# A change to a kernel

A Trainium2 kernel in raw Bass. Each change is traced through the code before it is run; then its result is given, and at the end why.

## The inputs

From the reference program:

~~~python
D_MODEL = 1024
BATCH = 1
SEQ = 512
DEPTH = 1
DEC_BATCH = 8
DEC_SEQ = 8
PAST_LEN = 4096
PAGE_SIZE = 128
D_MIX = D_MODEL
D_HGRN = D_MIX // 2
HGRN_HEADS = 4
HGRN_DK = D_HGRN // HGRN_HEADS
HGRN_DV = D_HGRN // HGRN_HEADS
HGRN_CHUNK = 32
D_SSM = D_MIX - D_HGRN
SSM_GROUP = 16
SSM_GROUPS = D_SSM // SSM_GROUP
SSM_STATE = 64
D_IN = 4 * D_HGRN + D_SSM
MOE_GROUPS = 4
MOE_PER_GROUP = 8
MOE_TOP_K = 2
D_EXPERT = D_MODEL // 4
EPS = 1e-6
DT_MIN = 1e-3
DT_MAX = 1e-1
MAX_REAL = -1e-4
kernel_name = 'hybrid_hgrn2_s5_hmoe_step'
~~~

The reference program's inputs, by name, type and shape:

~~~text
x_prompt: float32 [1, 512, 1024]
x_sample: float32 [8, 8, 1024]
c_prompt: float32 [1, 1024]
c_sample: float32 [8, 1024]
state_hgrn: float32 [1, 8, 4, 128, 128]
state_ssm_re: float32 [1, 8, 32, 64]
state_ssm_im: float32 [1, 8, 32, 64]
hgrn_lb_logits: float32 [2, 512]
w_ada: float32 [1, 1024, 6144]
b_ada: float32 [1, 6144]
norm_mix: float32 [1, 1024]
w_in: float32 [1, 1024, 2560]
hgrn_norm: float32 [1, 512]
ssm_a_re: float32 [1, 32, 64]
ssm_a_im: float32 [1, 32, 64]
ssm_log_dt: float32 [1, 32, 64]
ssm_b_re: float32 [1, 32, 64, 16]
ssm_b_im: float32 [1, 32, 64, 16]
ssm_c_re: float32 [1, 32, 16, 64]
ssm_c_im: float32 [1, 32, 16, 64]
ssm_d: float32 [1, 32, 16]
ssm_w_glu: float32 [1, 512, 512]
ssm_b_glu: float32 [1, 512]
ssm_norm: float32 [1, 512]
w_out: float32 [1, 1024, 1024]
norm_ffn: float32 [1, 1024]
moe_w_group: float32 [1, 1024, 4]
moe_b_group: float32 [1, 4]
moe_w_router: float32 [1, 4, 1024, 8]
moe_b_router: float32 [1, 4, 8]
moe_w_gate: float32 [1, 4, 8, 1024, 256]
moe_w_up: float32 [1, 4, 8, 1024, 256]
moe_w_down: float32 [1, 4, 8, 256, 1024]
w_ada_final: float32 [1024, 2048]
b_ada_final: float32 [2048]
norm_final: float32 [1024]
~~~

## The kernel

This version passes the check below. Parts that the changes do not touch are left out, as marked.

~~~python
from contextlib import ExitStack
import concourse.bass as bass
from concourse import mybir
F32 = mybir.dt.float32
U32 = mybir.dt.uint32
I32 = mybir.dt.int32
ALU = mybir.AluOpType
ACT = mybir.ActivationFunctionType
AX = mybir.AxisListType.X
PI = 3.141592653589793
def decoder_step(nc, a, o):
    P = 128
    D = a["x_prompt"].shape[2]
    TP = a["x_prompt"].shape[1]
    NB, TS = a["x_sample"].shape[0], a["x_sample"].shape[1]
    NS = NB * TS
    NT = TP + NS
    PT = TP // P
    TILES = PT + 1
    ROWS = [P] * PT + [NS]
    C9 = 1 + NB
    KC = D // P
    H = a["state_hgrn"].shape[2]
    DH = H * P
    CH = 32
    NCH = TP // CH
    G, NP = a["ssm_a_re"].shape[1:]
    GH = a["ssm_d"].shape[2]
    NPAIR = G // 2
    SF = G * GH // P
    L = 8
    NC = NT // L
    PC = TP // L
    NG, NE = a["moe_w_gate"].shape[1:3]
    E = NG * NE
    DE = a["moe_w_gate"].shape[4]
    EPS = 1e-6
    with ExitStack() as ctx:
        def sem(name):
            return ctx.enter_context(nc.semaphore(name))
        SLOT = KC * 512
        SLOTS = 6
        total = 53200
        sb = ctx.enter_context(nc.sbuf_tensor("sb", [P, total], F32))
        top = [SLOTS * SLOT]
        def take(n):
            top[0] += n
            assert top[0] <= total, top[0]
            return top[0] - n
        def at(off, n, rows=P):
            return sb[0:rows, off:off + n]
        def v2(off, n1, n2, rows=P):
            return at(off, n1 * n2, rows).rearrange("p (a b) -> p a b", a=n1)
        def v3(off, n1, n2, n3, rows=P):
            return at(off, n1 * n2 * n3, rows).rearrange("p (a b c) -> p a b c", a=n1, b=n2)
        slot = [at(k * SLOT, SLOT) for k in range(SLOTS)]
        EXT = 4 * SLOT
        MIXT = take(KC * NT)
        mixT = v2(MIXT, KC, NT)
        MAIN = take(0)
        F_, Q_, U_ = take(H * NT), take(H * NT), take(H * NT)
        V_, G_ = take(TILES * DH), take(TILES * DH)
        HT = take(KC * NT)
# ... lines 64 to 70 left out
        MASKP = take(P)
# ... lines 72 to 74 left out
        BIAS = take(512)
# ... lines 76 to 79 left out
        PARAMS = 80
        PROW = MIXT + 3904 + NT
# ... lines 82 to 90 left out
        oml = at(take(H), H)
        OV = top[0]
        Pw = [v2(take((L + 1) * NPAIR), L + 1, NPAIR) for _ in range(2)]
        BB = [v2(take(NPAIR * GH), NPAIR, GH) for _ in range(2)]
        CT = [v2(take(NPAIR * GH), NPAIR, GH) for _ in range(2)]
        X0 = [v2(take(NB * NPAIR), NB, NPAIR) for _ in range(2)]
        fin = [v2(take(C9 * NPAIR), C9, NPAIR) for _ in range(2)]
        PT_ = take(NPAIR * 24)
# ... lines 99 to 104 left out
        before = maskP
# ... lines 106 to 117 left out
        def rtile(n_):
            o_rt[0] += n_
            assert o_rt[0] <= rt + 600
            return o_rt[0] - n_
        RT = {}
# ... lines 123 to 135 left out
        R_ = EXT + TILES * D
        R = [v2(R_ + k * NPAIR * PC, NPAIR, PC) for k in range(2)]
# ... lines 138 to 144 left out
        AB = [v3(V_ + 1024 * k, 4, L, 2 * GH) for k in range(2)]
        Bl = [v3(V_ + 2048 + 1024 * k, 4, 2, P) for k in range(2)]
        qraw = at(V_ + 4096, NT)
        cmask = at(EXT + 4480, NT)
        CA = [v3(EXT + 1152 * k, 4, L + 1, 2 * GH) for k in range(2)]
# ... lines 150 to 152 left out
        Z_ = [v2(MIXT + 2304 + 256 * k, 4, PC) for k in range(2)]
# ... lines 154 to 159 left out
        Sr = [v2(EXT + 2560 + 512 * k, H, P) for k in range(3)]
        mtok = [at(EXT + 4096 + 512 * k, DH) for k in range(2)]
        TMP = EXT + 5120
        cum, d1, d2, Ex, Kh = [at(TMP + NT * k, NT) for k in range(5)]
        S0 = [v3(off, 4, H, P) for off in (TMP, OV)]
        Vm = v2(HT, 4, DH)
        sq1 = at(TMP + 2880, P)
        y2 = v2(HT, SF, NT)
        sqy = v2(HT + 2304, SF, NT)
        rsy = at(V_, NT)
        x = v2(MAIN, TILES, D)
        acc = v2(MAIN + TILES * D, TILES, D)
        g1b = v2(MAIN + TILES * D, 2, D)
        g2b = v2(MAIN + 2 * TILES * D, 2, D)
        sfb = v2(MAIN + 2 * TILES * D + 2 * D, 2, D)
        cfb = v2(MAIN + 2 * TILES * D + 4 * D, 2, D)
        xn2 = [at(MAIN + TILES * D + 2 * D + D * k, D) for k in range(2)]
        gffn = at(MAIN + TILES * D + 4 * D, D)
        B2b, A2b = sfb, cfb
        XG = MAIN + TILES * D
        xg = [at(XG + D * k, D) for k in range(2)]
        xT = [v2(XG + 2 * D + D * k, KC, P) for k in range(2)]
        yb = [at(MIXT + D * k, D) for k in range(2)]
        y1 = [at(D * t, D) for t in range(TILES)]
        h2T = mixT
        sg = [at(ROWS8 + 256 * k, DE) for k in range(2)]
# ... lines 186 to 188 left out
        ps = [ctx.enter_context(nc.psum_tensor(f"ps{k}", [P, 512], F32)) for k in range(8)]
        w_ada, w_fin, w_in = a["w_ada"][0], a["w_ada_final"], a["w_in"][0]
        def cols(w, j):
            return w.rearrange("(p c) n -> p c n", c=KC)[:, :, j * 512:(j + 1) * 512]
        PROJ = ["u", "f", "q", "i", "g"]
        WCOL = {"q": 0, "f": 1, "i": 2, "g": 3, "u": 4}
        ADA = [(v, h) for v in (0, 1) for h in (0, 1)]
        ADA2 = [(v, h) for v in (2, 3, 4, 5, 6, 7) for h in (0, 1)]
        ADA_S5, ADA_HGRN, ADA_ROUTER = ADA2[:6], ADA2[6:8], ADA2[8:]
        def ada_cols(v, h):
            return cols(w_ada, 2 * v + h) if v < 6 else cols(w_fin, 2 * (v - 6) + h)
# ... lines 200 to 205 left out
        GLU_PIECE = len(pieces)
# ... lines 207 to 209 left out
        N0 = len(pieces)
        assert N0 % 4 == 0
        h2_sem = [sem(f"h2_rows_out{k}") for k in range(2)]
        fin_in = [sem(f"y_rows_in{t}") for t in range(TILES)]
        landed = [sem(f"piece_landed{k}") for k in range(SLOTS)]
        SMALL = 4
        def u_offset(r, q, s):
            return uT[32 * q:32 * q + 32, r, :].rearrange("p (c a s) -> p s a c", a=2, s=4)[:, s]
        S = {n: sem(n) for n in (
            "y0_scaled", "gated", "identity", "bias_in", "fin_stored", "bc_g2", "q_ready", "cmask", "oml", "s5_ca", "ada_stored", "bc_g1", "bc_h2", "bc_fin",
            "c_in", "prm_in", "x_in", "bc_in", "small_in", "const", "const_step",
            "ada_mm", "ada_out", "csig", "cact", "ssq", "ms", "rms", "xn_ready",
            "tr_h", "h_dve", "h_act", "mod1", "act_step", "dve_step",
            "prm_exp", "prm_dve", "bc_tr", "bc_out", "proj_mm", "proj_act", "proj_dve",
            "s5_mat", "s5_tr", "s5_trout", "s5_T", "s5_Tout", "s5_U", "s5_W", "s5_X", "s5_Y", "s5_Yout", "s5_gin", "s5_g",
            "s5_fintr", "s5_finout",
            "lf", "cum_ready", "e_ready", "hprep", "kh_tr", "kh_out",
            "sc_mm", "sc_mask", "o_mm", "u_mm", "s_upd", "o_sq", "o_ms", "o_rms", "o_norm", "mix_tr", "mix_out",
            "s0_in", "vm_ready", "s0_new", "s0_out", "us_mm", "hs_out", "mod3", "ss_init", "s5_D", "s5_Up", "iota", "late_in",
# ... lines 229 to 247 left out
        ada_dram = nc.dram_tensor("conditioning_rows", [8, 1, D], F32, kind="Internal").ap()
        ada_tok = nc.dram_tensor("conditioning_of_tokens", [8, NB, TS, D], F32, kind="Internal").ap()
        h2_dram = nc.dram_tensor("h2_rows", [NT, D], F32, kind="Internal").ap()
        y_dram = nc.dram_tensor("y_rows", [2 * NT, D], F32, kind="Internal").ap()
        tab_dram = nc.dram_tensor("token_of_row", [P * E, 1], I32, kind="Internal").ap()
        NOWHERE = 1 << 20
        block = ctx.enter_context(nc.Block())
        def store_rows(eng, v, done):
            q = 32 * (v % 4)
            eng.dma_start(ada_dram[v], rows8[q:q + 1, v // 4, :]).then_inc(done, 16)
            eng.dma_start(ada_tok[v], sb[q + 1:q + C9, ROWS8 + D * (v // 4):ROWS8 + D * (v // 4 + 1)].unsqueeze(1)
                          .to_broadcast([NB, TS, D])).then_inc(done, 16)
        def token_rows(eng, v, dst, done):
            eng.dma_start(dst[:, 0, :], ada_dram[v].to_broadcast([P, D])).then_inc(done, 16)
            eng.dma_start(dst[0:NS, 1, :], ada_tok[v].rearrange("b t d -> (b t) d")).then_inc(done, 16)
        @block.sync
        def _(sp):
# ... lines 265 to 267 left out
            def expert_piece(i, k):
                half, kind = divmod(k, 3)
                for b in range(2):
                    e = i * 4 + (2 * half + (kind if kind < 2 else b))
                    src = (gsrc, usrc)[b] if kind < 2 else dsrc
                    src = src[bass.ds(e, 1)].rearrange("o p n -> (o p) n")
                    sp.dma_start(slot[k][:, b * SLOT // 2:(b + 1) * SLOT // 2], src).then_inc(landed[k], 16)
            sp.dma_start(c9[0:1, :], a["c_prompt"]).then_inc(S["c_in"], 16)
            sp.dma_start(sb[1:C9, C9IN:C9IN + D], a["c_sample"]).then_inc(S["c_in"], 16)
            for n in range(N0):
                if n == 1:
                    sp.wait_ge(S["bias_in"], 32)
                    sp.wait_ge(S["prm_in"], 16 * 7)
                if n >= 4:
# ... lines 282 to 285 left out
                else:
                    dst, src = slot[n % 4].rearrange("p (c n) -> p c n", c=KC), pieces[n]
                sp.dma_start(dst, src).then_inc(landed[n % 4], 16)
                if n == 1:
                    for t in range(TILES):
                        src = a["x_prompt"][0, t * P:(t + 1) * P, :] if t < PT else a["x_sample"].rearrange("b t d -> (b t) d")
                        sp.dma_start(xin[0:ROWS[t], t, :], src).then_inc(S["x_in"], 16)
                if n == GLU_PIECE + 2:
                    sp.wait_ge(S["hs_out"], 16)
# ... lines 295 to 301 left out
            def more_pieces(units):
                with sp.Fori(1, E // 4) as i:
                    for k in range(6):
                        if k in (2, 5):
                            sp.wait_ge(S["y_mm"], i * 4 * units + 2 * units * (k // 3 - 1))
                        else:
                            sp.wait_ge(S["gu_mm"], i * 4 * units + units * ((0, 1, 0, 2, 3)[k] - 3))
                        expert_piece(i, k)
            sp.wait_ge(S["ada_out"], 20)
            for v in (6, 7):
                store_rows(sp, v, S["fin_stored"])
            sp.wait_ge(S["fin_stored"], 16 * 4)
            sp.wait_ge(S["xn2_ready"], TILES)
            token_rows(sp, 6, sfb, S["bc_fin"])
# ... lines 316 to 323 left out
        def _(pool):
            n = [0]
            def step(ins):
                n[0] += 1
                ins.then_inc(S["const_step"], 1)
                pool.wait_ge(S["const_step"], n[0])
            pool.memset(ss, 1.0).then_inc(S["ss_init"], 1)
            step(pool.memset(ident, 0.0))
            pool.affine_select(out=ident, in_=ident, compare_op=ALU.not_equal, fill=1.0, base=0,
                               pattern=[[-1, P]], channel_multiplier=1).then_inc(S["identity"], 1)
            pool.wait_ge(S["identity"], 1)
            step(pool.memset(ones, 1.0))
            step(pool.memset(maskP, 1.0))
# ... lines 337 to 354 left out
            step(pool.memset(cmask[:, 0:TP:CH], 0.0))
            pool.memset(cmask[:, TP:NT:TS], 0.0).then_inc(S["cmask"], 1)
            pool.wait_ge(S["cmask"], 1)
            for r in range(SF):
                if r == 0:
# ... lines 360 to 363 left out
                    for q in range(4):
                        ins = pool.tensor_copy(Um[32 * s:32 * s + 32, q], u_offset(r, q, s))
                ins.then_inc(S["s5_Up"], 1)
                pool.wait_ge(S["s5_Up"], r + 1)
                if r == 1:
                    for m in range(H):
                        pool.wait_ge(S["proj_act"], 9 + m)
                        pool.tensor_tensor(qT[:, m, :], qT[:, m, :], qraw, ALU.mult).then_inc(S["q_ready"], 1)
                        pool.wait_ge(S["q_ready"], m + 1)
            pool.wait_ge(S["late_in"], 16 * (2 + NG))
            step(pool.iota(iota_i.bitcast(mybir.dt.int32), pattern=[[1, E]], base=0, channel_multiplier=0))
            pool.tensor_copy(iota, iota_i.bitcast(mybir.dt.int32)).then_inc(S["iota"], 1)
            pool.tensor_copy(wrc[:, :, 0:NG], wgrp)
            for g in range(NG):
                ins = pool.tensor_copy(wrc[:, :, NG + NE * g:NG + NE * (g + 1)], wrt[:, g])
            ins.then_inc(S["iota"], 1)
            step(pool.iota(tokid.bitcast(I32), pattern=[[P, TILES]], base=0, channel_multiplier=1))
            pool.tensor_copy(pcol, tokid.bitcast(I32)[:, 0:1]).then_inc(S["rowid"], 1)
            step(pool.iota(xix.bitcast(I32), pattern=[[0, E]], base=NOWHERE, channel_multiplier=0))
            pool.dma_start(tab_dram.rearrange("(p e) o -> p (e o)", e=E), xix.bitcast(I32)).then_inc(S["tab0"], 16)
            pool.wait_ge(S["sc_mask"], TILES)
            step(pool.memset(before, 1.0))
            pool.affine_select(out=before, in_=before, compare_op=ALU.is_gt, fill=0.0, base=0,
                               pattern=[[1, P]], channel_multiplier=-1).then_inc(S["before"], 1)
            pool.wait_ge(S["ada_out"], 16)
            for v in (2, 3, 4, 5):
                store_rows(pool, v, S["ada_stored"])
            pool.wait_ge(S["flag"], 1)
            dense = pool.value_load(flag[0:1, :].bitcast(I32), min_val=0, max_val=1)
            with pool.If(dense > 0):
                pool.wait_ge(S["tab0"], 16)
            with pool.Else():
                def at_rows(t_ap):
                    return bass.IndirectOffsetOnAxis(ap=t_ap.bitcast(U32), axis=0)
                pool.wait_ge(S["pos"], 2)
                pool.wait_ge(S["tab0"], 16)
                for t in range(TILES):
                    for k in range(2):
                        pool.indirect_dma_start(out=tab_dram, out_offset=at_rows(pos[k][0:ROWS[t], t:t + 1]),
                                                in_=tokid[0:ROWS[t], t:t + 1].bitcast(I32), in_offset=None,
                                                bounds_check=P * E - 1, oob_is_err=False).then_inc(S["tab_set"], 16)
                pool.wait_ge(S["tab_set"], 16 * 2 * TILES)
                pool.dma_start(xix.bitcast(I32), tab_dram.rearrange("(p e) o -> p (e o)", e=E)).then_inc(S["ix_in"], 16)
                pool.wait_ge(S["h2_dve"], TILES)
                pool.wait_ge(S["tr2"], 2 * TILES)
                for k in range(2):
                    ins = pool.memset(xg[k], 0.0)
                ins.then_inc(S["xg_init"], 1)
                pool.wait_ge(S["xg_init"], 1)
                pool.wait_ge(S["ix_in"], 16)
                pool.wait_ge(h2_sem[0], 16 * 3)
                pool.wait_ge(h2_sem[1], 16 * 2)
                def gather(e):
                    pool.indirect_dma_start(out=xg[e % 2], out_offset=None, in_=h2_dram,
                                            in_offset=at_rows(xix[:, e:e + 1]), bounds_check=NT - 1,
                                            oob_is_err=False).then_inc(S[f"xg{e % 2}"], 16)
                gather(0)
                gather(1)
                pool.wait_ge(S["pos"], 5)
                for e in range(-2, E):
                    if e + 4 < E:
# ... lines 425 to 441 left out
        def _(act):
            n = [0]
            def step(ins):
                n[0] += 1
                ins.then_inc(S["act_step"], 1)
                act.wait_ge(S["act_step"], n[0])
            def load_rows(r0, n_, src):
                act.dma_start(sb[r0:r0 + n_, prow_off:prow_off + P], src).then_inc(S["prm_in"], 16)
            prow_off = PROW
            load_rows(0, 8, a["hgrn_lb_logits"].rearrange("l (h p) -> (l h) p", p=P))
# ... lines 452 to 455 left out
            act.dma_start(sb[64:80, prow_off:prow_off + P].rearrange("p (s q) -> p s q", s=4),
                          a["ssm_d"][0].rearrange("(r g) h -> r (g h)", g=2).unsqueeze(1)
                          .to_broadcast([NPAIR, 4, 2 * GH])).then_inc(S["prm_in"], 16)
            act.dma_start(bias16[0:12, :], a["b_ada"].rearrange("l (j n) -> (l j) n", n=512)).then_inc(S["bias_in"], 16)
            act.dma_start(sb[12:16, BIAS:BIAS + 512],
                          a["b_ada_final"].rearrange("(j n) -> j n", n=512)).then_inc(S["bias_in"], 16)
            act.wait_ge(S["c_in"], 32)
            act.activation(c9s, c9, ACT.Sigmoid).then_inc(S["csig"], 1)
# ... lines 464 to 467 left out
            for k, name in enumerate(("ssm_c_re", "ssm_c_im")):
                src = a[name][0].rearrange("(r g) h p -> r h g p", g=2)
                for half in range(2):
                    for g in range(2):
                        act.dma_start(crow[:, 2 * k + half, g * NP:(g + 1) * NP],
                                      src[8 * half:8 * half + 8, :, g, :]).then_inc(S["bc_in"], 16)
            for k, name in enumerate(("state_ssm_re", "state_ssm_im")):
                act.dma_start(xrow[:, k, :], a[name][0].rearrange("b (r g) p -> (b r) (g p)", g=2)).then_inc(S["bc_in"], 16)
# ... lines 476 to 479 left out
            def ada_wait():
                ada_n[0] += 1
                act.wait_ge(S["ada_mm"], ada_n[0])
                return ps[(ada_n[0] - 1) % 2]
            b = ada_wait()
            act.copy(cT, b[:, 0:KC * C9].rearrange("p (c r) -> p c r", c=KC)).then_inc(S["ada_out"], 1)
            b = ada_wait()
            act.copy(prm, b[:, 0:PARAMS]).then_inc(S["ada_out"], 1)
            act.wait_ge(S["ada_out"], 2)
            act.activation(par[0], prm[:, 48:64], ACT.Exp).then_inc(S["prm_exp"], 1)
            act.wait_ge(S["prm_dve"], 1)
            act.activation(par[2], par[1], ACT.Exp).then_inc(S["prm_exp"], 1)
            act.activation(par[3], par[1], ACT.Exp, scale=float(L)).then_inc(S["prm_exp"], 1)
            act.activation(lb, par[4][:, 0:H], ACT.Exp).then_inc(S["prm_exp"], 1)
            act.activation(oml, par[4][:, H:2 * H], ACT.Exp).then_inc(S["prm_exp"], 1)
            act.wait_ge(S["prm_dve"], 2)
            act.activation(par[5], par[6], ACT.Sin).then_inc(S["prm_exp"], 1)
            act.activation(par[7], par[8], ACT.Sin).then_inc(S["prm_exp"], 1)
            def ada_row(v, h):
                bank = ada_wait()
                r = 32 * (v % 4)
                act.copy(rows8[r:r + C9, v // 4, h * 512:(h + 1) * 512], bank[r:r + C9, :]).then_inc(S["ada_out"], 1)
            def ada_col(v):
                bank = ada_wait()
                act.copy(adaT[:, v], bank[:, 0:KC * C9].rearrange("p (c r) -> p c r", c=KC)).then_inc(S["ada_out"], 1)
            for v, h in ADA:
                ada_row(v, h)
# ... lines 507 to 525 left out
            def proj_cols(unit):
# ... lines 527 to 532 left out
                if unit >= 8:
                    if unit > 8:
                        act.wait_ge(S["q_ready"], unit - 8)
                    act.activation(qraw[:, 0:TP], b0[:, :], ACT.Copy, scale=float(P) ** -0.5)
                    ins = act.activation(qraw[:, TP:NT], b1[:, 0:NS], ACT.Copy, scale=float(P) ** -0.5)
                ins.then_inc(S["proj_act"], 1)
            def proj_rows(unit):
                t, r = (unit - 12) % TILES, ROWS[(unit - 12) % TILES]
                act.wait_ge(S["proj_mm"], unit + 1)
                act.activation((V if unit < 17 else Gt)[0:r, t, :], ps[4 + unit % 4][0:r, :],
                               ACT.Copy if unit < 17 else ACT.Sigmoid).then_inc(S["proj_act"], 1)
# ... lines 544 to 552 left out
            def beside_s5(j):
                for w in beside[j]:
                    ada_row(*w) if j >= 4 else proj_cols(w)
# ... lines 556 to 591 left out
            for h in range(H):
                if h >= 1:
                    act.wait_ge(S["hprep"], h)
                act.wait_ge(S["oml"], 1)
                act.activation(d1, fT[:, h, :], ACT.Ln, scale=oml[:, h:h + 1], bias=lb[:, h:h + 1]).then_inc(S["lf"], 1)
                act.wait_ge(S["cum_ready"], h + 1)
                act.activation(Ex, cum, ACT.Exp).then_inc(S["e_ready"], 1)
# ... lines 599 to 606 left out
                act.copy(KhT[:, 0:PT, h * P:(h + 1) * P], ps[2][:, :].rearrange("p (t n) -> p t n", t=PT))
                act.copy(KhT[0:NS, PT, h * P:(h + 1) * P], ps[3][0:NS, 0:P]).then_inc(S["kh_out"], 1)
            proj_rows(21)
            act.wait_ge(S["hprep"], H)
            act.wait_ge(S["kh_tr"], H)
            def load_s0(half):
                act.dma_start(S0[half].rearrange("k b h v -> k (b h) v"),
                              a["state_hgrn"][0, 4 * half:4 * half + 4].rearrange("b h k v -> k (b h) v"))\
                   .then_inc(S["s0_in"], 16)
# ... lines 616 to 642 left out
                k2 += per[t]
                act.wait_ge(S["mix_tr"], t + 1)
                act.copy(mixT[:, 0:H, t * P:t * P + r], ps[3].rearrange("p (c t) -> p c t", c=H)[:, :, 0:r])\
                   .then_inc(S["mix_out"], 1)
            act.wait_ge(S["s0_out"], 32)
            act.dma_start(gfin, a["norm_final"].unsqueeze(0).to_broadcast([P, D])).then_inc(S["late_in"], 16)
            act.dma_start(wgrp, a["moe_w_group"][0].rearrange("(p c) g -> p c g", c=KC)).then_inc(S["late_in"], 16)
            for g in range(NG):
                act.dma_start(wrt[:, g], a["moe_w_router"][0, g].rearrange("(p c) e -> p c e", c=KC)).then_inc(S["late_in"], 16)
            for m in range(SF):
                act.wait_ge(S["glu_mm"], m + 1)
                act.activation(y2[:, m, 0:TP], ps[2 + 2 * (m % 2)][:, :], ACT.Sigmoid, bias=prm[:, 8 + m:9 + m])
                act.activation(y2[:, m, TP:NT], ps[3 + 2 * (m % 2)][:, 0:NS], ACT.Sigmoid, bias=prm[:, 8 + m:9 + m])\
                   .then_inc(S["glu_sig"], 1)
            act.wait_ge(S["glu_rt"], 1)
            act.activation(rsy, rsy, ACT.Sqrt).then_inc(S["glu_rt"], 1)
            act.wait_ge(S["glu_mix"], 1)
            act.wait_ge(S["ada_stored"], 128)
            token_rows(act, 2, g1b, S["bc_g1"])
            for t in range(TILES):
                src = a["x_prompt"][0, t * P:(t + 1) * P, :] if t < PT else a["x_sample"].rearrange("b t d -> (b t) d")
                act.dma_start(x[0:ROWS[t], t, :], src).then_inc(S["xr_in"], 16)
            act.dma_start(gffn, a["norm_ffn"].to_broadcast([P, D])).then_inc(S["gffn_in"], 16)
            token_rows(act, 4, A2b, S["bc_h2"])
            token_rows(act, 3, B2b, S["bc_h2"])
            token_rows(act, 5, g2b, S["bc_g2"])
            def late_row(v, h):
                act.wait_ge(S["ada_mm"], 17 + 2 * (v - 6) + h)
                r = 32 * (v % 4)
                act.copy(rows8[r:r + C9, v // 4, h * 512:(h + 1) * 512], ps[2 + h][r:r + C9, :]).then_inc(S["ada_out"], 1)
            for t in range(TILES):
                r = ROWS[t]
                act.wait_ge(S["x2"], t + 1)
                act.activation(xn2[t % 2][0:r, :], x[0:r, t, :], ACT.Square, accum_out=ss[0:r, t:t + 1])\
                   .then_inc(S["x2_sq"], 1)
                act.wait_ge(S["x2_ms"], t + 1)
                act.activation(rs[0:r, t:t + 1], ss[0:r, t:t + 1], ACT.Sqrt).then_inc(S["x2_rt"], 1)
                act.wait_ge(S["xn2_ready"], t + 1)
                act.dma_start(h2_dram[t * P:t * P + r, :], xn2[t % 2][0:r, :]).then_inc(h2_sem[t % 2], 16)
                if t == PT:
                    for v, h in ADA_ROUTER[:2]:
# ... lines 684 to 694 left out
            act.activation(RT["e1"], RT["dv"], ACT.Exp).then_inc(S["rt_exp2"], 1)
            act.wait_ge(S["fin_stored"], 64)
            act.wait_ge(S["ada_stored"], 128)
            act.wait_ge(S["flag"], 1)
            dense = act.value_load(flag[0:1, :].bitcast(I32), min_val=0, max_val=1)
# ... lines 700 to 702 left out
                    def gate_sigmoid(k):
                        r = ROWS[k % TILES]
                        act.wait_ge(S["gu_mm"], base + (k + 1))
                        act.activation(sg[k % 2][0:r, :], ps[k % 2][0:r, 0:DE], ACT.Sigmoid).then_inc(S["g_sig"], 1)
# ... lines 707 to 714 left out
            with act.Else():
                def turned(base, k):
                    act.wait_ge(S["xt_mm"], 2 * base + 2 * k + 2)
                    act.copy(xT[k % 2][:, 4:KC, :].rearrange("p c t -> p (c t)"), ps[1][:, :]).then_inc(S["xt_act"], 1)
                def gates(base, k):
                    act.wait_ge(S["gu_mm"], base + (k + 1))
                    act.activation(sg[k % 2], ps[2 + k % 2][:, 0:DE], ACT.Sigmoid).then_inc(S["g_sig"], 1)
# ... lines 722 to 743 left out
                for t in range(TILES):
                    r = ROWS[t]
                    act.wait_ge(fin_in[t], 32)
                    act.activation(acc[0:r, t, :], acc[0:r, t, :], ACT.Copy, scale=RT["w0"][0:r, t:t + 1])\
                        .then_inc(S["y0_scaled"], 1)
            for t in range(TILES):
                act.wait_ge(S["x3"], t + 1)
# ... lines 751 to 761 left out
        def _(dve):
            n = [0]
            def link(ins):
                n[0] += 1
                ins.then_inc(S["dve_step"], 1)
                dve.wait_ge(S["dve_step"], n[0])
            def tt(out, x0, x1, op):
                return dve.tensor_tensor(out, x0, x1, op)
            def cprod(t, ar, ai, br, bi):
                tt(t[0], ar, br, ALU.mult)
                tt(t[1], ai, bi, ALU.mult)
                tt(t[2], ar, bi, ALU.mult)
                link(tt(t[3], ai, br, ALU.mult))
            dve.wait_ge(S["csig"], 1)
            tt(c9, c9, c9s, ALU.mult).then_inc(S["cact"], 1)
            a_im = prm[:, 32:48]
            dve.wait_ge(S["ada_out"], 2)
            dve.tensor_scalar(par[9], prm[:, 16:32], -1e-4, None, ALU.min)
            link(tt(par[11][:, 0:H], prm[:, 0:H], prm[:, H:2 * H], ALU.max))
# ... lines 781 to 785 left out
            MAGIC = 12582912.0
# ... lines 787 to 794 left out
            LIM = 3.1415925
# ... lines 796 to 801 left out
            dve.tensor_scalar(noml, lb, -1.0, None, ALU.add)
            dve.tensor_scalar(oml, lb, -1.0, 1.0, ALU.mult, ALU.add).then_inc(S["oml"], 1)
            dve.memset(Pw[0][:, 0, :], 1.0)
            dve.memset(Pw[1][:, 0, :], 0.0)
# ... lines 806 to 867 left out
            def powers(X, r1, r2, idx, count, by):
                m_ = [at(t_, count * NPAIR).rearrange("p (j r) -> p j r", r=NPAIR) for t_ in tq]
                b_ = [z.unsqueeze(1).to_broadcast([P, count, NPAIR]) for z in by]
                cprod(m_, X[0][:, r1:r1 + count, :], X[1][:, r1:r1 + count, :], b_[0], b_[1])
                tt(X[0][:, idx:idx + count, :], m_[0], m_[1], ALU.subtract)
                link(tt(X[1][:, idx:idx + count, :], m_[2], m_[3], ALU.add))
# ... lines 874 to 879 left out
            RT_ = [z.rearrange("p r c -> p c r") for z in R]
# ... lines 881 to 926 left out
            for r in range(SF):
# ... lines 928 to 942 left out
                W = [ps[2 + k][:, 0:4 * NC].rearrange("p (q c) -> p q c", q=4) for k in range(2)]
# ... lines 944 to 977 left out
                link(tt(y, y, at(tq[1], NT), ALU.mult))
            dve.wait_ge(S["cmask"], 1)
            dve.wait_ge(S["q_ready"], H)
            for h in range(H):
                dve.wait_ge(S["lf"], h + 1)
# ... lines 983 to 1005 left out
            def mask(t):
                r = ROWS[t]
                dve.wait_ge(S["sc_mm"], t + 1)
                if t >= 2:
                    dve.wait_ge(S["o_mm"], t - 1)
                mk = (maskP if t < PT else maskS).unsqueeze(1).to_broadcast([r, H, r])
                tt(sT[t % 2][0:r, :, 0:r], ps[2][0:r, :].rearrange("p (h t) -> p h t", h=H)[:, :, 0:r], mk, ALU.mult)\
                    .then_inc(S["sc_mask"], 1)
            def norm_o(t):
# ... lines 1015 to 1021 left out
                for h in range(H):
                    hs = slice(h * P, (h + 1) * P)
                    ins = dve.scalar_tensor_tensor(out=mtok[t % 2][0:r, hs], in0=ps[4 + t % 2][0:r, hs], scalar=rs[0:r, h:h + 1],
                                                   in1=Gt[0:r, t, hs], op0=ALU.mult, op1=ALU.mult)
                ins.then_inc(S["o_norm"], 1)
            mask(0)
            for t in range(PT):
# ... lines 1029 to 1069 left out
            dve.wait_ge(S["glu_ss"], 1)
            dve.tensor_scalar(rsy[:, 0:TP], ps[6][:, :], 1.0 / DH, EPS, ALU.mult, ALU.add)
            dve.tensor_scalar(rsy[:, TP:NT], ps[7][:, 0:NS], 1.0 / DH, EPS, ALU.mult, ALU.add).then_inc(S["glu_rt"], 1)
            dve.wait_ge(S["glu_rt"], 2)
            link(dve.reciprocal(rsy, rsy))
            for m in range(SF):
                ins = dve.scalar_tensor_tensor(out=mixT[:, H + m, :], in0=y2[:, m, :], scalar=prm[:, 12 + m:13 + m], in1=rsy,
                                               op0=ALU.mult, op1=ALU.mult)
            ins.then_inc(S["glu_mix"], 1)
            dve.wait_ge(S["bc_h2"], 64)
            dve.wait_ge(S["bc_g1"], 32)
            dve.wait_ge(S["late_in"], 16 * (2 + NG))
            dve.wait_ge(S["xr_in"], 16 * TILES)
            dve.wait_ge(S["gffn_in"], 16)
            dve.scalar_tensor_tensor(out=A2b[:, 0, :], in0=A2b[:, 0, :], scalar=1.0, in1=gffn, op0=ALU.add, op1=ALU.mult)
            link(dve.scalar_tensor_tensor(out=A2b[0:NS, 1, :], in0=A2b[0:NS, 1, :], scalar=1.0, in1=gffn[0:NS, :],
                                          op0=ALU.add, op1=ALU.mult))
            def copy_turned(t):
                r = ROWS[t]
                dve.wait_ge(S["tr2"], 2 * t + 1)
                dve.tensor_copy(h2T[:, 0:4, t * P:t * P + r], ps[4 + 2 * (t % 2)].rearrange("p (c t) -> p c t", c=4)[:, :, 0:r])\
                    .then_inc(S["h2_dve"], 1)
            for t in range(TILES):
                r, kind = ROWS[t], int(t == PT)
                dve.wait_ge(S["wo_mm"], t + 1)
                if t >= 2:
                    dve.wait_ge(S["tr2"], 2 * (t - 1))
                    dve.wait_ge(h2_sem[t % 2], 16 * (t // 2))
                tmp = xn2[t % 2][0:r, :]
                for j in range(2):
                    js = slice(512 * j, 512 * j + 512)
                    ins = tt(tmp[:, js], ps[2 * (t % 2) + j][0:r, :], g1b[0:r, kind, js], ALU.mult)
                ins.then_inc(S["wo_t"], 1)
                dve.wait_ge(S["wo_t"], t + 1)
                tt(x[0:r, t, :], x[0:r, t, :], tmp, ALU.add).then_inc(S["x2"], 1)
                if t >= 1:
                    copy_turned(t - 1)
                dve.wait_ge(S["x2_sq"], t + 1)
                dve.tensor_scalar(ss[0:r, t:t + 1], ss[0:r, t:t + 1], 1.0 / D, EPS, ALU.mult, ALU.add).then_inc(S["x2_ms"], 1)
                dve.wait_ge(S["x2_rt"], t + 1)
                link(dve.reciprocal(rs[0:r, t:t + 1], rs[0:r, t:t + 1]))
                link(dve.scalar_tensor_tensor(out=tmp, in0=x[0:r, t, :], scalar=rs[0:r, t:t + 1], in1=A2b[0:r, kind, :],
                                              op0=ALU.mult, op1=ALU.mult))
                tt(tmp, tmp, B2b[0:r, kind, :], ALU.add).then_inc(S["xn2_ready"], 1)
            copy_turned(PT)
# ... lines 1115 to 1202 left out
            def final_gains():
                dve.wait_ge(S["bc_fin"], 64)
                dve.wait_ge(S["bc_g2"], 32)
                dve.scalar_tensor_tensor(out=cfb[:, 0, :], in0=cfb[:, 0, :], scalar=1.0, in1=gfin, op0=ALU.add, op1=ALU.mult)
                dve.scalar_tensor_tensor(out=cfb[0:NS, 1, :], in0=cfb[0:NS, 1, :], scalar=1.0, in1=gfin[0:NS, :],
                                         op0=ALU.add, op1=ALU.mult).then_inc(S["mod3"], 1)
                dve.wait_ge(S["mod3"], 1)
            dve.wait_ge(S["fin_stored"], 64)
            dve.wait_ge(S["ada_stored"], 128)
            def gate2(t):
                r, kind = ROWS[t], int(t == PT)
                tt(acc[0:r, t, :], acc[0:r, t, :], g2b[0:r, kind, :], ALU.mult).then_inc(S["gated"], 1)
                dve.wait_ge(S["gated"], t + 1)
                tt(x[0:r, t, :], x[0:r, t, :], acc[0:r, t, :], ALU.add).then_inc(S["x3"], 1)
            dense = dve.value_load(flag[0:1, :].bitcast(I32), min_val=0, max_val=1)
            with dve.If(dense > 0):
                dve.wait_ge(h2_sem[0], 16 * 3)
                dve.wait_ge(h2_sem[1], 16 * 2)
                dve.memset(at(MAIN + TILES * D, TILES * D), 0.0).then_inc(S["acc_zero"], 1)
                dve.wait_ge(S["acc_zero"], 1)
                with dve.Fori(0, E // 4) as i:
                    base = i * (4 * TILES)
                    def act_unit(k):
                        r = ROWS[k % TILES]
                        dve.wait_ge(S["g_sig"], base + (k + 1))
                        tt(aa[k % 2][0:r, :], ps[k % 2][0:r, 0:DE], sg[k % 2][0:r, :], ALU.mult).then_inc(S["gs_mul"], 1)
                        dve.wait_ge(S["gs_mul"], base + (k + 1))
                        tt(aa[k % 2][0:r, :], ps[k % 2][0:r, DE:], aa[k % 2][0:r, :], ALU.mult).then_inc(S["act_ready"], 1)
# ... lines 1231 to 1247 left out
                def turned(base, k):
                    dve.wait_ge(S["xt_mm"], 2 * base + 2 * k + 1)
                    dve.tensor_copy(xT[k % 2][:, 0:4, :].rearrange("p c t -> p (c t)"), ps[0][:, :]).then_inc(S["xt_dve"], 1)
                def acts(base, k):
                    dve.wait_ge(S["g_sig"], base + (k + 1))
                    tt(aa[k % 2], ps[2 + k % 2][:, 0:DE], sg[k % 2], ALU.mult).then_inc(S["gs_mul"], 1)
                    dve.wait_ge(S["gs_mul"], base + (k + 1))
                    tt(aa[k % 2], ps[2 + k % 2][:, DE:], aa[k % 2], ALU.mult).then_inc(S["act_ready"], 1)
                def four(base, first, last):
                    for k in range(4):
                        if not (last and k == 3):
                            acts(base, k + 1)
                        if not (last and k >= 2):
                            turned(base, k + 2)
                        dve.wait_ge(S["y_mm"], base + (k + 1))
                        if not (first and k < 2):
                            dve.wait_ge(S[f"ys{k % 2}"], base * 8 + 16 * (k // 2))
                        dve.tensor_copy(yb[k % 2][:, 512:], ps[7][:, :]).then_inc(S["yb_dve"], 1)
# ... lines 1266 to 1292 left out
            def mm(out, lhsT, rhs, start, stop):
                return pe.matmul(out, lhsT, rhs, start=start, stop=stop, skip_group_check=True)
            ada_n = [0]
            def ada_bank():
                ada_n[0] += 1
                if ada_n[0] > 2:
                    pe.wait_ge(S["ada_out"], ada_n[0] - 2)
                return ps[(ada_n[0] - 1) % 2]
            piece = [0]
            def next_piece():
                p_ = piece[0]
                piece[0] += 1
                pe.wait_ge(landed[p_ % 4], 16 * (p_ // 4 + 1))
                return slot[p_ % 4].rearrange("p (c n) -> p c n", c=KC)
# ... lines 1307 to 1317 left out
            def ada_row(v, h):
                bank = ada_bank()
                w = next_piece()
                q = 32 * (v % 4)
                for c in range(KC):
                    ins = mm(bank[q:q + C9, :], cT[:, c, :], w[:, c, :], c == 0, False)
                j = 2 * v + h
                mm(bank[q:q + C9, :], ident[0:16, j:j + 1].to_broadcast([16, C9]), bias16, False, True).then_inc(S["ada_mm"], 1)
            def ada_col(v):
                bank = ada_bank()
                pe.wait_ge(S["ada_out"], ada_n[0] - 1)
                q = 32 * (v % 4)
                for c in range(KC):
                    ins = pe.transpose(bank[:, C9 * c:C9 * (c + 1)], rows8[q:q + C9, v // 4, c:D:KC], ident[q:q + C9, q:q + C9])
                ins.then_inc(S["ada_mm"], 1)
            def turn_tile(t, src, banks, done):
                r = ROWS[t]
                for c in range(KC):
                    ins = pe.transpose(banks[c // 4][:, P * (c % 4):P * (c % 4) + r], src[0:r, c:D:KC], ident[0:r, 0:r])
                    if c % 4 == 3:
                        ins.then_inc(done, 1)
            def turn_x(t):
                pe.wait_ge(S["xn_ready"], t + 1)
                if t >= 2:
                    pe.wait_ge(S["h_dve"], t - 1)
                    pe.wait_ge(S["h_act"], t - 1)
                turn_tile(t, xin[:, t, :], (ps[2 + 2 * (t % 2)], ps[3 + 2 * (t % 2)]), S["tr_h"])
# ... lines 1345 to 1373 left out
            def proj_rows(unit):
                if unit in (12, 17):
                    w_now[0] = next_piece()
                w, t = w_now[0], (unit - 12) % TILES
                r = ROWS[t]
                if unit >= 16:
                    pe.wait_ge(S["proj_act"], unit - 3)
                if unit == 21:
                    pe.wait_ge(S["proj_dve"], 1)
                for c in range(KC):
                    ins = mm(ps[4 + unit % 4][0:r, :], hT[:, c, t * P:t * P + r], w[:, c, :], c == 0, c == KC - 1)
                ins.then_inc(S["proj_mm"], 1)
# ... lines 1386 to 1396 left out
            def beside_s5(j):
                if j == 4:
                    pe.wait_ge(S["proj_act"], 12)
                for w in beside[j]:
                    ada_row(*w) if j >= 4 else proj_cols(w)
# ... lines 1402 to 1464 left out
            def scores(t):
                r = ROWS[t]
                if t >= 1:
                    pe.wait_ge(S["sc_mask"], t)
                for h in range(H):
                    ts = slice(t * P, t * P + r)
                    ins = mm(ps[2][0:r, P * h:P * h + r], fT[:, h, ts], Qt[:, h, ts], True, True)
                ins.then_inc(S["sc_mm"], 1)
# ... lines 1473 to 1544 left out
            def out_part(t, j, cs):
                r = ROWS[t]
                for c in cs:
                    ins = mm(ps[2 * (t % 2) + j][0:r, :], mixT[:, c, t * P:t * P + r], w_out[j][:, c, :], c == 0, c == KC - 1)
                return ins
# ... lines 1550 to 1561 left out
            def out_proj(t):
                if t >= 2:
                    pe.wait_ge(S["wo_t"], t - 1)
                for j in range(2):
                    ins = out_part(t, j, range(H if t < 2 else 0, KC))
                ins.then_inc(S["wo_mm"], 1)
            def late_row(j):
                v, h = ADA_ROUTER[j]
                w = next_piece()
                if j >= 2:
                    pe.wait_ge(S["ada_out"], 16 + j - 1)
                q = 32 * (v % 4)
                for c in range(KC):
                    mm(ps[2 + h][q:q + C9, :], cT[:, c, :], w[:, c, :], c == 0, False)
                jj = 2 * v + h
                mm(ps[2 + h][q:q + C9, :], ident[0:16, jj:jj + 1].to_broadcast([16, C9]), bias16, False, True)\
                    .then_inc(S["ada_mm"], 1)
# ... lines 1579 to 1601 left out
            def ranks():
                pe.wait_ge(S["SM_ready"], 1)
                pe.wait_ge(S["before"], 1)
                for t in range(TILES + 1):
                    r = ROWS[t] if t < TILES else P
                    out = ps[1][0:r, E * t:E * (t + 1)]
                    for s in range(t):
                        ins = mm(out, ones[0:ROWS[s], 0:r], SM[0:ROWS[s], s, :], s == 0, t == TILES and s == TILES - 1)
                    if t < TILES:
                        ins = mm(out, before[0:r, 0:r], SM[0:r, t, :], t == 0, True)
                ins.then_inc(S["rank_mm"], 1)
# ... lines 1613 to 1659 left out
                def landed_at(s):
                    return (16 * (N0 // 4) if s < 4 else 0) + 32
                def turn(base, k):
                    pe.wait_ge(S[f"xg{k % 2}"], base * 8 + 16 * (k // 2 + 1))
                    if not (isinstance(base, int) and base + k == 0):
                        pe.wait_ge(S["xt_dve"], base + k)
                        pe.wait_ge(S["xt_act"], base + k)
                    turn_tile(0, xg[k % 2], (ps[0], ps[1]), S["xt_mm"])
                def gate_up(base, k):
                    s = (0, 1, 3, 4)[k % 4]
                    pe.wait_ge(landed[s], base * 8 + (32 * (k // 4) + landed_at(s)))
                    pe.wait_ge(S["xt_dve"], base + (k + 1))
                    pe.wait_ge(S["xt_act"], base + (k + 1))
                    if not (isinstance(base, int) and base + k < 2):
                        pe.wait_ge(S["act_ready"], base + (k - 1))
                    w = slot[s].rearrange("p (b c f) -> p c b f", b=2, c=KC)
                    for c in range(KC):
                        ins = mm(ps[2 + k % 2][:, :].rearrange("p (b f) -> p b f", b=2), xT[k % 2][:, c, :], w[:, c],
                                 c == 0, c == KC - 1)
                    ins.then_inc(S["gu_mm"], 1)
                def turn_act(base, k):
                    pe.wait_ge(S["act_ready"], base + (k + 1))
                    if not (isinstance(base, int) and base + k < 2):
                        pe.wait_ge(S["at_out"], base + (k - 1))
                    for f in range(2):
                        ins = pe.transpose(ps[4 + k % 2][:, P * f:P * (f + 1)], aa[k % 2][:, f:DE:2], ident)
                    ins.then_inc(S["at_mm"], 1)
                def down(base, k):
                    s = (2, 5)[k // 2]
                    pe.wait_ge(landed[s], base * 8 + landed_at(s))
                    pe.wait_ge(S["at_out"], base + (k + 1))
                    if not (isinstance(base, int) and base + k == 0):
                        pe.wait_ge(S["yb_act"], base + k)
                        pe.wait_ge(S["yb_dve"], base + k)
                    w = slot[s].rearrange("p (e c n) -> p e c n", e=2, c=2)[:, k % 2]
                    for j in range(2):
                        for f in range(2):
                            ins = mm(ps[6 + j][:, :], aT[k % 2][:, f, :], w[:, f, 512 * j:512 * j + 512], f == 0, f == 1)
                    ins.then_inc(S["y_mm"], 1)
                def four(base, last):
                    for k in range(4):
                        turn_act(base, k)
                        if not (last and k == 3):
                            gate_up(base, k + 1)
                        if not (last and k >= 2):
                            turn(base, k + 2)
                        down(base, k)
# ... lines 1707 to 1713 left out
_OUTS = [("y_prompt", (1, 512, 1024)), ("y_sample", (8, 8, 1024)), ("hgrn_prompt", (1, 1, 4, 128, 128)),
         ("ssm_re_prompt", (1, 1, 32, 64)), ("ssm_im_prompt", (1, 1, 32, 64)), ("hgrn_sample", (1, 8, 4, 128, 128)),
         ("ssm_re_sample", (1, 8, 32, 64)), ("ssm_im_sample", (1, 8, 32, 64))]
def kernel(**inputs):
# ... lines 1718 to 1723 left out
    for name, value in inputs.items():
        value = _np.ascontiguousarray(value)
        arrays[f"in_{name}"] = value
        a[name] = nc.dram_tensor(f"in_{name}", value.shape, _mybir.dt.from_np(value.dtype), kind="ExternalInput").ap()
    for name, shape in _OUTS:
        o[name] = nc.dram_tensor(f"out_{name}", shape, _mybir.dt.float32, kind="ExternalOutput").ap()
# ... lines 1730 to 1733 left out
~~~

## The check

Each version is built for the chip and then run in the instruction-level simulator with its race detector on. The run must end, and the outputs must be finite and agree with the reference within bounds. A version can fail by a data race, a semaphore race, a deadlock, NaN or inf, wrong values, a read of memory that it has not written, or a refusal by the build. The simulator fills memory that was never written with NaN and refuses most reads of bytes that still belong to an earlier tile. The race detector takes semaphore waits and drains, with what follows from them, as order. Queue order serves between TensorE's matmuls and transposes, except in the row-tile case below; on another engine it does not order a compute instruction's write after an earlier compute instruction's read, whatever the distance. It also counts as data races, when nothing orders them, two engines on one PSUM bank and 32-partition quadrant, reads included; two matmuls from different row tiles of one tiling mode into one bank and quadrant; and two Pool instructions in which different Q7 cores both read or both write the same 16 partitions, the cores being counted from each operand's start partition. A wait on an engine's compute instruction covers its earlier compute instructions. Most reads of SBUF or PSUM bytes last written under another tensor's name are refused, padding included.

## Change 1, to the kernel above

~~~diff
--- before.py
+++ after.py
@@ -166,14 +166,14 @@
         sq1 = at(TMP + 2880, P)
         y2 = v2(HT, SF, NT)
         sqy = v2(HT + 2304, SF, NT)
-        rsy = at(V_, NT)
+        rsy = at(G_ + D, NT)
         x = v2(MAIN, TILES, D)
         acc = v2(MAIN + TILES * D, TILES, D)
-        g1b = v2(MAIN + TILES * D, 2, D)
+        g1b = v2(MAIN + TILES * D + 2 * D, 2, D)
         g2b = v2(MAIN + 2 * TILES * D, 2, D)
         sfb = v2(MAIN + 2 * TILES * D + 2 * D, 2, D)
         cfb = v2(MAIN + 2 * TILES * D + 4 * D, 2, D)
-        xn2 = [at(MAIN + TILES * D + 2 * D + D * k, D) for k in range(2)]
+        xn2 = [at(MAIN + TILES * D + D * k, D) for k in range(2)]
         gffn = at(MAIN + TILES * D + 4 * D, D)
         B2b, A2b = sfb, cfb
         XG = MAIN + TILES * D
@@ -370,6 +370,9 @@
                         pool.wait_ge(S["proj_act"], 9 + m)
                         pool.tensor_tensor(qT[:, m, :], qT[:, m, :], qraw, ALU.mult).then_inc(S["q_ready"], 1)
                         pool.wait_ge(S["q_ready"], m + 1)
+            pool.wait_ge(S["ada_out"], 16)
+            for v in (2, 3, 4, 5):
+                store_rows(pool, v, S["ada_stored"])
             pool.wait_ge(S["late_in"], 16 * (2 + NG))
             step(pool.iota(iota_i.bitcast(mybir.dt.int32), pattern=[[1, E]], base=0, channel_multiplier=0))
             pool.tensor_copy(iota, iota_i.bitcast(mybir.dt.int32)).then_inc(S["iota"], 1)
@@ -385,9 +388,6 @@
             step(pool.memset(before, 1.0))
             pool.affine_select(out=before, in_=before, compare_op=ALU.is_gt, fill=0.0, base=0,
                                pattern=[[1, P]], channel_multiplier=-1).then_inc(S["before"], 1)
-            pool.wait_ge(S["ada_out"], 16)
-            for v in (2, 3, 4, 5):
-                store_rows(pool, v, S["ada_stored"])
             pool.wait_ge(S["flag"], 1)
             dense = pool.value_load(flag[0:1, :].bitcast(I32), min_val=0, max_val=1)
             with pool.If(dense > 0):
@@ -406,13 +406,13 @@
                 pool.dma_start(xix.bitcast(I32), tab_dram.rearrange("(p e) o -> p (e o)", e=E)).then_inc(S["ix_in"], 16)
                 pool.wait_ge(S["h2_dve"], TILES)
                 pool.wait_ge(S["tr2"], 2 * TILES)
+                pool.wait_ge(h2_sem[0], 16 * 3)
+                pool.wait_ge(h2_sem[1], 16 * 2)
                 for k in range(2):
                     ins = pool.memset(xg[k], 0.0)
                 ins.then_inc(S["xg_init"], 1)
                 pool.wait_ge(S["xg_init"], 1)
                 pool.wait_ge(S["ix_in"], 16)
-                pool.wait_ge(h2_sem[0], 16 * 3)
-                pool.wait_ge(h2_sem[1], 16 * 2)
                 def gather(e):
                     pool.indirect_dma_start(out=xg[e % 2], out_offset=None, in_=h2_dram,
                                             in_offset=at_rows(xix[:, e:e + 1]), bounds_check=NT - 1,
@@ -649,6 +649,15 @@
             act.dma_start(wgrp, a["moe_w_group"][0].rearrange("(p c) g -> p c g", c=KC)).then_inc(S["late_in"], 16)
             for g in range(NG):
                 act.dma_start(wrt[:, g], a["moe_w_router"][0, g].rearrange("(p c) e -> p c e", c=KC)).then_inc(S["late_in"], 16)
+            def load_x(t):
+                src = a["x_prompt"][0, t * P:(t + 1) * P, :] if t < PT else a["x_sample"].rearrange("b t d -> (b t) d")
+                act.dma_start(x[0:ROWS[t], t, :], src).then_inc(S["xr_in"], 16)
+            act.wait_ge(S["ada_stored"], 128)
+            act.wait_ge(S["o_norm"], TILES)
+            token_rows(act, 2, g1b, S["bc_g1"])
+            for t in range(PT):
+                load_x(t)
+            act.dma_start(gffn, a["norm_ffn"].to_broadcast([P, D])).then_inc(S["gffn_in"], 16)
             for m in range(SF):
                 act.wait_ge(S["glu_mm"], m + 1)
                 act.activation(y2[:, m, 0:TP], ps[2 + 2 * (m % 2)][:, :], ACT.Sigmoid, bias=prm[:, 8 + m:9 + m])
@@ -657,14 +666,9 @@
             act.wait_ge(S["glu_rt"], 1)
             act.activation(rsy, rsy, ACT.Sqrt).then_inc(S["glu_rt"], 1)
             act.wait_ge(S["glu_mix"], 1)
-            act.wait_ge(S["ada_stored"], 128)
-            token_rows(act, 2, g1b, S["bc_g1"])
-            for t in range(TILES):
-                src = a["x_prompt"][0, t * P:(t + 1) * P, :] if t < PT else a["x_sample"].rearrange("b t d -> (b t) d")
-                act.dma_start(x[0:ROWS[t], t, :], src).then_inc(S["xr_in"], 16)
-            act.dma_start(gffn, a["norm_ffn"].to_broadcast([P, D])).then_inc(S["gffn_in"], 16)
             token_rows(act, 4, A2b, S["bc_h2"])
             token_rows(act, 3, B2b, S["bc_h2"])
+            load_x(PT)
             token_rows(act, 5, g2b, S["bc_g2"])
             def late_row(v, h):
                 act.wait_ge(S["ada_mm"], 17 + 2 * (v - 6) + h)
@@ -1076,14 +1080,15 @@
                 ins = dve.scalar_tensor_tensor(out=mixT[:, H + m, :], in0=y2[:, m, :], scalar=prm[:, 12 + m:13 + m], in1=rsy,
                                                op0=ALU.mult, op1=ALU.mult)
             ins.then_inc(S["glu_mix"], 1)
-            dve.wait_ge(S["bc_h2"], 64)
+            def ffn_gain():
+                dve.wait_ge(S["bc_h2"], 64)
+                dve.wait_ge(S["gffn_in"], 16)
+                dve.scalar_tensor_tensor(out=A2b[:, 0, :], in0=A2b[:, 0, :], scalar=1.0, in1=gffn, op0=ALU.add, op1=ALU.mult)
+                link(dve.scalar_tensor_tensor(out=A2b[0:NS, 1, :], in0=A2b[0:NS, 1, :], scalar=1.0, in1=gffn[0:NS, :],
+                                              op0=ALU.add, op1=ALU.mult))
             dve.wait_ge(S["bc_g1"], 32)
             dve.wait_ge(S["late_in"], 16 * (2 + NG))
-            dve.wait_ge(S["xr_in"], 16 * TILES)
-            dve.wait_ge(S["gffn_in"], 16)
-            dve.scalar_tensor_tensor(out=A2b[:, 0, :], in0=A2b[:, 0, :], scalar=1.0, in1=gffn, op0=ALU.add, op1=ALU.mult)
-            link(dve.scalar_tensor_tensor(out=A2b[0:NS, 1, :], in0=A2b[0:NS, 1, :], scalar=1.0, in1=gffn[0:NS, :],
-                                          op0=ALU.add, op1=ALU.mult))
+            dve.wait_ge(S["xr_in"], 16 * PT)
             def copy_turned(t):
                 r = ROWS[t]
                 dve.wait_ge(S["tr2"], 2 * t + 1)
@@ -1101,7 +1106,11 @@
                     ins = tt(tmp[:, js], ps[2 * (t % 2) + j][0:r, :], g1b[0:r, kind, js], ALU.mult)
                 ins.then_inc(S["wo_t"], 1)
                 dve.wait_ge(S["wo_t"], t + 1)
+                if t == PT:
+                    dve.wait_ge(S["xr_in"], 16 * TILES)
                 tt(x[0:r, t, :], x[0:r, t, :], tmp, ALU.add).then_inc(S["x2"], 1)
+                if t == 0:
+                    ffn_gain()
                 if t >= 1:
                     copy_turned(t - 1)
                 dve.wait_ge(S["x2_sq"], t + 1)
~~~

### Trace

1. The hunks, in order.
 - a: `rsy` moves from `V_` to `G_ + D`; `g1b` and `xn2` exchange places inside the acc area.
 - b: Pool's `store_rows` for v 2..5, with its `ada_out` wait, moves before the `late_in` wait.
 - c: the same lines leave their old place after `before`.
 - d: Pool's two `h2_sem` waits move ahead of the `xg` memset.
 - e: ACT defines `load_x`. Before the GLU it waits `ada_stored` 128 and `o_norm` 5, then issues `g1b`, x tiles 0..3 and `gffn`.
 - f: ACT's old block goes; `load_x(PT)` stays after `glu_mix`, behind the A2b and B2b loads.
 - g: DVE puts the A2b gain into `ffn_gain` and waits `xr_in` for 16 * PT.
 - h: DVE waits `xr_in` for 16 * TILES at t == PT and calls `ffn_gain` at t == 0.

2. Addresses in fp32 columns: MIXT 24576, MAIN = F_ 29184, Q_ 31488, U_ 33792, V_ 36096, G_ 38656, HT 41216. So x is 29184..34304, with tiles 0..3 ending at 33280. The new xn2 is 34304..36352, the new g1b 36352..38400, gffn 38400..39424, g2b 39424..41472, and the new rsy 39680..40256. There is no growth.

3. Hunk a, rsy: can it meet a live reader of Gt? It covers Gt tile 2 and part of tile 3, read by `norm_o` as `in1=Gt[0:r, t, hs]`. DVE queue order would not order this write after that read. DVE first waits `glu_ss`, a PE signal; PE's mix transposes consume `mtok` after `o_norm`, and ACT waits `mix_tr` 5 before its GLU work. The PE waits themselves are in lines left out. The g2b load overlaps rsy, but `token_rows(act, 5, g2b, ...)` stands after ACT's `glu_mix` wait, which covers the last rsy read. No fault shows here.

4. Hunk a, xn2 and g1b against the later tenants. `xg` is 34304..36352, now exactly xn2. Its memset must follow the PE reads of xn2 and the h2 stores. PE is covered by `pool.wait_ge(S["tr2"], 2 * TILES)`. The stores use h2_sem[0] for tiles 0, 2, 4 (48) and h2_sem[1] for tiles 1, 3 (32); hunk d puts those waits before the memset, so the move is needed and complete. `xT` is 36352..38400, now g1b. DVE waits `wo_t` t + 1 after every g1b read, and ACT's xT write follows `xt_mm`, hence the gathers and Pool's `h2_dve` wait, which covers those DVE reads. The dense memset covers the whole area either way.

5. Hunks b and c: can Pool stall at `ada_out` 16? ACT's counts are 2 for cT and prm, 4 for ADA, 2 for the `ada_col` calls (partly unseen), 6 for ADA_S5 and 2 for ADA_HGRN, total 16. The late rows wait `ada_mm` 17 and upward, which agrees. ADA_HGRN is v = 5, so all rows 2..5 are written at 16. ACT's new `ada_stored` wait needs 4 * 2 * 16 = 128 from Pool, and Pool's stores no longer sit behind `late_in`. The only ada outputs in the printed ACT work from the new wait onward are those of the late rows, so the first 16 ada outputs precede it. No cycle is visible.

6. Hunk e: are the overwritten bytes free? x tiles 0..3 cover F_ and Q_ up to 33280. g1b and gffn cover V_ and the first one and a half tiles of Gt. ACT has waited `s0_out` 32, `mix_tr` 5 and now `o_norm` 5. A DVE wait covers earlier DVE work, and `o_norm` for a tile follows its `o_mm`. U_ starts at 33792, so tiles 0..3 do not touch it; x tile 4, 33280..34304, does, and it stays after `glu_mix`. Some HGRN reader lines are left out, so nothing is claimed from them.

7. Hunks f and g: which increments can satisfy `dve.wait_ge(S["xr_in"], 16 * PT)`? The threshold is 64. `load_x(0..3)` adds 4 * 16 = 64, and `load_x(4)` adds 16 more to the same semaphore. The question is whether tile 4's DMA may be in flight while one of tiles 0..3 has not landed, before DVE passes the wait.
 - ACT between `load_x(3)` and `load_x(PT)` waits on `glu_mm` 1..4, `glu_rt` 1 and `glu_mix` 1. None of these comes from an x load.
 - DVE increments `glu_mix` before it reaches the `xr_in` wait, so `glu_mix` does not show that 64 was met.
 - ACT has no `xr_in` wait of its own.
 So tile 4 is issued unordered with the completion of tiles 0..3. The time spent in GLU is no order. The Trainium skill's DMA page states that completion is not FIFO per issuing engine and that a shared semaphore can be filled by a later DMA's early engine increments. For tile 4, [64, 1024], all 16 engines may post before a lagging part of tile 3. Values such as 16 + 16 + 16 + 8 + 8 give 64 with tile 3 half landed.

8. Does a later wait repair it? The trip at t = 0 reaches `tt(x[0:r, t, :], x[0:r, t, :], tmp, ALU.add)` with only the 64 wait behind it. The wait of 80 is guarded by `if t == PT`, after tiles 0..3 are read. In the version before, the single wait was for all 80, which only all five DMAs can meet. The h2 stores avoid the same trap with one semaphore per parity and a wait before reuse. So the 64 wait can be met by different increments, and x tile 0 could also be read unlanded.

9. Hunk h, rest: `bc_g1` 32 is both its DMAs, `gffn_in` 16 its one, `bc_h2` 64 its four; each is a full count. `ffn_gain` at t = 0 links its last write, and A2b is first read later in the same trip. Its two instructions touch A2b[:, 0] and A2b[0:NS, 1], disjoint. ACT's `load_x(PT)` needs nothing from `ffn_gain`, so no deadlock arises. `bc_g1` is for both g1b rows, and tile 4's gate multiply does not touch x.

10. Weighing: the address exchange and Pool moves close on printed waits. The `xr_in` wait for 64 does not: five unordered DMAs increment it and only four are meant. That ambiguity holds on every schedule for a detector of such waits; stale x is its possible data consequence. The forecast is a semaphore race on `xr_in`.

Verdict before the run: it fails with a semaphore race (chance of passing: 8 in 100).

### Result

The version failed with a semaphore race.

~~~text
SemaphoreRace: Activation (I-1255) increments semaphore 204:xr_in from 64 to 80 and is not ordered after DVE (I-2575)'s wait for it >= 64, which can be met by Activation (I-1231) (incremented it to 16), Activation (I-1232) (incremented it to 32), Activation (I-1233) (incremented it to 48), Activation (I-1234) (incremented it to 64) and also by Activation (I-1232) (incremented it to 32), Activation (I-1233) (incremented it to 48), Activation (I-1234) (incremented it to 64) and this update: on hardware the wait may pass after either.
~~~

## Trying a fix

Step 7 found this: Activation (I-1255) is `load_x(PT)`, raising `xr_in` from 64 to 80, and DVE (I-2575) is the wait for 16 * PT. ACT must see 64 before it issues tile 4, which needs no extra semaphore.

~~~diff
--- before.py
+++ after.py
@@ -669,4 +669,5 @@
             token_rows(act, 4, A2b, S["bc_h2"])
             token_rows(act, 3, B2b, S["bc_h2"])
+            act.wait_ge(S["xr_in"], 16 * PT)
             load_x(PT)
             token_rows(act, 5, g2b, S["bc_g2"])
~~~

Before `load_x(PT)` only the four earlier loads can raise `xr_in`, so ACT's wait for 64 needs all of them complete. Tile 4's increment is then ordered after the increments that DVE's wait counts, and its threshold keeps one meaning. Those loads wait on nothing later in ACT, so no deadlock arises. The remaining risk is a data race on the bytes loaded early, over HGRN operands whose last readers stand partly in lines left out. Chance of passing: 85 in 100.

The patched version passed the check.

The run confirms that ACT's wait for 64 before `load_x(PT)` removes the race and shows no second fault; the patched version was not run on a chip. It cures the fault by real order. The price is overlap: tile 4's load, and the g2b load and the rest of ACT's stream behind it, cannot be issued until tiles 0 to 3 have landed. A semaphore of its own for tile 4 would avoid that. The other hunks stay, though none was tested alone.

## Why change 1 failed

Several DMAs may share a semaphore under a wait for a part of them only if each later increment is ordered after that wait, or after the increments that it counts. The message reports tile 4's increment as meeting neither condition; the Trainium skill's DMA page gives the ground: completion is not FIFO per issuing engine.

By that page the result on a chip could be wrong: DVE could add to an x tile not fully landed. This was not run on a chip. Before change 1, the only wait was `16 * TILES`, 80, which all five must meet.

The trace in hindsight. The forecast before the run was right. Step 7 decided it, and step 8 correctly saw that the 80 wait comes too late for tiles 0 to 3.

Step 6's "`o_norm` for a tile follows its `o_mm`" is not shown to be false, but lines at the start of `norm_o` are left out, so it was inferred and not read; steps 3 and 5 also leaned on unseen lines and said so. Step 6 is loose in saying that g1b and gffn cover V_: g1b starts at 36352, 256 columns after V_ starts at 36096.

Step 7's "all 16 engines may post before a lagging part of tile 3" is false: by the same DMA page an engine's increment lands only after that engine's earlier writes, and tiles 3 and 4 both run on all 16 engines. Its case 16 + 16 + 16 + 8 + 8 stands, because it needs only some engines to be ahead of the others.

The patched version keeps the moved addresses, the earlier `store_rows` and the moved `h2_sem` waits, so the doubts of steps 3 to 6 about those raised no objection in the simulator. The data race that the try's forecast left open did not show.

To carry over. When a wait counts only some of a semaphore's increments, as when a wait for all its DMAs is lowered to a part of them, check that every increment that it does not count is ordered after the wait or after the increments that it counts; otherwise make the issuing engine wait for those increments first, or give the later DMA its own semaphore.
